# A change to a kernel

A Trainium2 kernel in Tile. Each change is traced through the code before it is run; then its result is given, and at the end why.

## The inputs

From the reference program:

~~~python
D_MODEL = 1024
BATCH = 1
SEQ = 512
DEPTH = 2
DEC_BATCH = 1
DEC_SEQ = 256
PAST_LEN = 128
GRID_W = 64
N_EVEN = (DEPTH + 1) // 2
N_ODD = DEPTH // 2
S5_WIDTH = D_MODEL // 2
S5_GROUP = 16
S5_GROUPS = S5_WIDTH // S5_GROUP
S5_STATE = 64
DT_MIN = 1e-3
DT_MAX = 1e-1
NA_HEAD_DIM = 64
NA_HEADS = (D_MODEL // 2) // NA_HEAD_DIM
NA_WIDTH = NA_HEADS * NA_HEAD_DIM
NA_ROWS_MAX = 8
NA_COLS = 16
EVEN_IN = S5_WIDTH + 3 * NA_WIDTH
EVEN_MIX = S5_WIDTH + NA_WIDTH
GQA_HEAD_DIM = 64
GQA_HEADS = D_MODEL // GQA_HEAD_DIM
GQA_KV_HEADS = GQA_HEADS // 4
GQA_GROUP = GQA_HEADS // GQA_KV_HEADS
WINDOW = 128
BLOCK = 128
ODD_IN = (GQA_HEADS + 2 * GQA_KV_HEADS) * GQA_HEAD_DIM
ODD_MIX = GQA_HEADS * GQA_HEAD_DIM
T5_BUCKETS = 32
T5_MAX_DIST = 128
D_FF = 2816
RMS_EPS = 1e-6
NEG_INF = -1e30
kernel_name = 'hybrid_s5_natten_swa_encoder'
~~~

The reference program's inputs, by name, type and shape:

~~~text
x_prompt: float32 [1, 512, 1024]
x_sample: float32 [1, 256, 1024]
norm_ffn: float32 [2, 2, 1024]
w_ffn_gate: float32 [2, 2, 1024, 2816]
w_ffn_up: float32 [2, 2, 1024, 2816]
w_ffn_down: float32 [2, 2, 2816, 1024]
norm_mix: float32 [2, 1024]
w_in_even: float32 [1, 1024, 2048]
s5_lam_re: float32 [1, 2, 32, 64]
s5_lam_im: float32 [1, 2, 32, 64]
s5_log_dt: float32 [1, 2, 32]
s5_b_re: float32 [1, 2, 32, 64, 16]
s5_b_im: float32 [1, 2, 32, 64, 16]
s5_c_re: float32 [1, 2, 32, 16, 64]
s5_c_im: float32 [1, 2, 32, 16, 64]
s5_d: float32 [1, 512]
s5_w_glu: float32 [1, 512, 512]
s5_b_glu: float32 [1, 512]
na_rpb: float32 [1, 8, 15, 31]
w_out_even: float32 [1, 1024, 1024]
w_in_odd: float32 [1, 1024, 1536]
gqa_sink: float32 [1, 16]
w_out_odd: float32 [1, 1024, 1024]
t5_table: float32 [32, 16]
norm_final: float32 [1024]
~~~

## The kernel

This version passes the check below. Parts that the changes do not touch are left out, as marked.

~~~python
# ... lines 1 to 6 stand in the diff
from concourse import mybir
from concourse.masks import make_identity
F32 = mybir.dt.float32
F32R = mybir.dt.float32r
I32 = mybir.dt.int32
AF = mybir.ActivationFunctionType
# ... lines 13 to 15 left out
P = 128
DM = 1024
KM = DM // P
NP, NS = 512, 256
NT = NP + NS
DFF = 2816
NF = DFF // P
# ... lines 23 to 27 left out
NCH = NT // CH
NCP = NP // CH
G = 32
TILES = [4, 5, 0, 1, 2, 3]
# ... lines 32 to 37 left out
class Trunk:
    def __init__(self, ctx, tc, a, y_p, y_s):
        self.tc, self.nc, self.a, self.y_p, self.y_s = tc, tc.nc, a, y_p, y_s
        nc = self.nc
        self.cp = ctx.enter_context(tc.tile_pool(name="cp", bufs=1))
        self.xp = ctx.enter_context(tc.tile_pool(name="xp", bufs=1))
        self.wp = ctx.enter_context(tc.tile_pool(name="wp", bufs=1))
        self.pp = ctx.enter_context(tc.tile_pool(name="pp", bufs=8, space=PSUM))
        self.dp = ctx.enter_context(tc.tile_pool(name="dp", bufs=1, space=DRAM))
        self.ident = self.cp.tile([P, P], F32, name="ident")
        make_identity(nc, self.ident)
        warm = self.cp.tile([P, 1], F32, name="one")
        nc.vector.memset(warm, 1.0)
        nc.scalar.activation(warm, warm, AF.Sqrt)
        self.one = warm
        self.x = [self.xp.tile([P, DM], F32, name=f"x{t}", tag=f"x{t}") for t in range(6)]
        self.queue = deque()
        self.look = 4
        self.stream = self.weights()
    def warm(self, after):
        w = self.cp.tile([P, 1], F32, tag="warm", name="warm", bufs=2)
        self.nc.scalar.activation(w, after, AF.Sqrt, bias=self.one, scale=0.0)
    def ps(self):
        return self.pp.tile([P, 512], F32, tag="ps", name="ps")
    def raw(self, src=None):
        r = self.wp.tile([P, 1024], F32, tag="raw", name="raw", bufs=7)
        if src is not None:
            self.nc.sync.dma_start(r, src)
        return r
    def big(self, shape, dt=F32, name="big"):
        return self.wp.tile(shape, dt, tag="big", name=name, bufs=9)
    def split(self, hl, lo, src):
        nc = self.nc
# ... lines 71 to 77 stand in the diff
        v = self.nc.vector
        def block(n, *at):
            r = self.raw(self.a[n][at])
# ... lines 81 to 97 stand in the diff
            v.tensor_add(s1, a21, a22)
            v.tensor_sub(a21, a11, a21)
# ... lines 100 to 130 stand in the diff
        yield from fast(0)
        for f in [0, 1, 2, 3] + [4 + e + h for h in range(4) for e in (8, 0, 4)]:
            yield from block("w_in_even", f)
        yield from out("w_out_even", 1, 0)
        for f in range(2):
            yield from block("s5_wg", f)
        for kb, half in ((1, 1), (0, 0), (0, 1)):
            yield from out("w_out_even", kb, half)
        yield from fast(1)
        yield from fast(2)
        for f in (8, 9):
            yield from block("w_in_odd", f)
        for e in range(2):
            yield from block("w_v_odd", e)
        for f in range(8):
            yield from block("w_in_odd", f)
        for kb, half in ((0, 0), (0, 1), (1, 0), (1, 1)):
            yield from out("w_out_odd", kb, half)
        yield from fast(3)
    def fetch(self, n):
        while len(self.queue) < n:
            w = next(self.stream, None)
            if w is None:
                return
            self.queue.append(w)
    def take(self, *key):
        self.fetch(1)
        k, w = self.queue.popleft()
        assert k == key, (k, key)
        self.fetch(self.look)
        return w
    def norm_half(self, t, out):
        ss = self.cp.tile([P, 4], F32, tag="ss", name="ss", bufs=6)
        self.nc.scalar.activation(out[:, 0:512], self.x[t][:, 0:512], AF.Square, accum_out=ss[:, 0:1])
        self.nc.gpsimd.tensor_scalar(ss[:, 1:2], ss[:, 0:1], 1.0 / DM, EPS, ALU.mult, ALU.add)
        return ss
    def norm_rows(self, t, gb, out, ss, parts=1):
        nc = self.nc
        nc.scalar.activation(out[:, 512:1024], self.x[t][:, 512:1024], AF.Square, accum_out=ss[:, 2:3])
        nc.scalar.activation(ss[:, 3:4], ss[:, 2:3], AF.Sqrt, bias=ss[:, 1:2], scale=1.0 / DM)
        nc.vector.reciprocal(ss[:, 0:1], ss[:, 3:4])
        for e in range(parts):
            c = slice(e * DM // parts, (e + 1) * DM // parts)
            nc.vector.scalar_tensor_tensor(out[:, c], self.x[t][:, c], ss[:, 0:1], gb[:, c], ALU.mult, ALU.mult)
    def gain(self, row):
        gb = self.raw()
        self.nc.sync.dma_start(gb, row.partition_broadcast(P))
        return gb
    def gemm(self, o, w, act, k0, n, kk=range(KM), last=KM - 1):
        for k in kk:
            for j, i in ((0, 0), (0, 1), (1, 0)):
                self.nc.tensor.matmul(o, w[k // 4][:, j, k % 4 * P : (k % 4 + 1) * P], act[i][k // 4][:, k % 4, k0 : k0 + n],
                                      start=k == 0 and (j, i) == (0, 0), stop=k == last and (j, i) == (1, 0))
    def ffn(self, q, norm, tail, extra=None):
        nc = self.nc
        v = nc.vector
        B = norm.B
        H = NT // 2
# ... lines 189 to 198 stand in the diff
                for k in range(4):
                    for j, i in ((0, 0), (0, 1), (1, 0)):
# ... lines 201 to 263 stand in the diff
            rest = norm.rest()
            for s in (norm.turn, g[0], u[0], norm.turn, g[1], u[1], g1[0], u1[0], g1[1], u1[1]):
                s()
            next(rest)
            for z in zip(g[2:], u[2:]):
                if z[0] is not g[2]:
                    next(rest, None)
                for s in z:
# ... lines 272 to 306 stand in the diff
        def step(n):
            if not st:
                if tail:
                    self.warm(act(0, 3)[:, NP - 1 : NP].bitcast(F32))
                    st["t"] = tail()
                st["w"] = [self.take(name, half, 2 * kb + e // 2, e % 2) for e in range(4)]
            t = TILES[n]
            o = self.ps()
            m = 0
            for k in range(4):
                for j, i in ((0, 0), (1, 0), (0, 1)):
                    nc.tensor.matmul(o, act(i, k)[:, t * P : (t + 1) * P], st["w"][k][:, j], start=m == 0, stop=m == 11)
                    m += 1
            xs = self.x[t][:, half * 512 : (half + 1) * 512]
            nc.vector.tensor_add(xs, o, xs)
            if tail:
                st["t"].before(t)
                st["t"].after(t)
        return [lambda n=n: step(n) for n in range(6)]
    def fgemm(self, f, hn, evac, norm=None, kk=KM):
        st = {}
        def part(n, k0, m, ks):
            if not st:
                st["w"] = [self.take(*z) for z in f]
            if ks[0] == 0:
                st["o"] = self.ps()[:, 0:m]
            self.gemm(st["o"], st["w"], hn, k0, m, ks, kk - 1)
            if ks[-1] == kk - 1:
                evac(st["o"], k0, m)
            if n == 0 and norm:
                norm.finish()
        h = kk // 2
        return [lambda: part(0, NP, NS, range(kk)), lambda: part(1, 0, NP, range(h)), lambda: part(2, 0, NP, range(h, kk))]
    def s5_matrices(self, pool, spare):
# ... lines 341 to 347 left out
        keep = [self.raw(), pool.tile([P, 480], F32, name="s5k")]
        R = [self.raw(), spare]
        class Room:
            def __init__(self, *tiles):
                self.at = [[t, 0] for t in tiles]
            def __call__(self, shape=(P, G)):
                n = math.prod(shape[1:])
                r = next(r for r in self.at if r[1] + n <= r[0].shape[1])
# ... lines 356 to 358 left out
                return z.rearrange(f"p ({names}) -> p {names}", **dict(zip("abcde", shape[1:]))) if len(shape) > 2 else z
# ... lines 360 to 391 left out
        (t, k, r, r2), sn, cs = tmp, sm(), sm()
# ... lines 393 to 440 left out
        v.tensor_scalar(ai2[:, 0], abi, -1.0, None, ALU.mult)
# ... lines 442 to 452 left out
        for h in range(2):
            s = slice(16 * h, 16 * h + 16)
            for e in range(2):
# ... lines 456 to 458 left out
                v.tensor_scalar(a8[:, 1, h, e], bi, (-1.0, 1.0)[e], None, ALU.mult)
# ... lines 460 to 475 left out
        def start(q):
            gs = slice(2 * q, 2 * q + 2)
            b, c = bc[q % 2][:, 0], bc[q % 2][:, 1]
            if q + 1 < G // 2:
                load(q + 1)
            pb_ = lambda z, r: z[:, r, gs, :].unsqueeze(3).to_broadcast(shp)
            cb_ = lambda z: z.unsqueeze(2).to_broadcast(shp)
            gp = nc.gpsimd
            n1, n2 = (w1e[:, e * 64 : (e + 1) * 64].rearrange("p (r g c) -> p r g c", r=2, g=2) for e in range(2))
            crb, cib = (z[:, gs].unsqueeze(2).to_broadcast([P, 2, 16]) for z in (cr, ci))
# ... lines 486 to 506 stand in the diff
            c = bc[q % 2][:, 1]
            pt = self.ps()
            w1f = w1.rearrange("p g r t c -> p (g r t c)")
            for e in range(4):
                nc.tensor.transpose(pt[:, e * P : (e + 1) * P], w1f[:, e * P : (e + 1) * P], self.ident)
            nc.scalar.copy(w1e, pt)
            pe, pf = self.ps(), self.ps()
# ... lines 514 to 522 left out
            nc.scalar.copy(ee[:, 0:128], pe[0:64, 0:128])
            nc.scalar.copy(ee[:, 128:240], pf[0:64, 0:112])
            v.scalar_tensor_tensor(ee[:, 112:128], eye, dsk[:, q : q + 1], ee[:, 112:128], ALU.mult, ALU.add)
# ... lines 526 to 529 left out
        load(0)
        for q in range(G // 2 + 1):
            if q:
                finish(q - 1)
                yield
# ... lines 535 to 543 stand in the diff
        yield
    def mixer0(self, norm, tail):
        nc, a = self.nc, self.a
        hn, big = norm.hn, self.big
        Ud = self.dp.tile([CH, G // 8, P, NCH], F32, name="Ud")
        Yd = self.dp.tile([CH, G // 8, P, NCH], F32, name="Yd")
        with ExitStack() as ctx:
            mp = ctx.enter_context(self.tc.tile_pool(name="mix0", bufs=1))
            uT = big([P, 4, CH, NCH], name="uT")
            for f in range(4):
                def evac(o, k0, n, f=f):
                    c0 = k0 // CH
                    nc.scalar.copy(uT[:, f, :, c0 : c0 + n // CH].rearrange("p t n -> p n t"), o.rearrange("p (n t) -> p n t", t=CH))
                weave(self.fgemm(two("w_in_even", f), hn, evac, norm if f == 0 else None))
                nc.sync.dma_start(Ud[:, f].rearrange("t p n -> p t n"), uT[:, f])
            U = big([P, G, NCH], name="U")
# ... lines 560 to 562 left out
            qT, vT = (big([P, 4, NT], name=n) for n in ("qT", "vT"))
            def qkv(h):
                z = {}
                def one(e):
                    def evac(o, k0, n):
                        if e not in z:
                            z[e] = self.raw()[:, :NT] if e else qT[:, h]
                        r = RP if k0 == 0 else RS
                        nc.scalar.activation(z[e][:, k0 : k0 + n].rearrange("p (c r) -> p r c", r=r), o.rearrange("p (r c) -> p r c", r=r),
                                             AF.Copy, scale=GQ if e == 0 else 1.0)
                    return self.fgemm(two("w_in_even", 4 + 4 * e + h), hn, evac)
                def turn():
                    vt = [vT[:, h % 2 * 2 + e].rearrange("p (b n) -> p b n", n=P) for e in range(2)]
                    for e, b in enumerate(range(0, len(NA_V), 3)):
                        pt = self.ps()[:, : 3 * P].rearrange("p (b n) -> p b n", n=P)
                        blk = NA_V[b : b + 3]
                        for c, (k0, nk) in enumerate(blk):
                            nc.tensor.transpose(pt[:nk, c], z[2][:, k0 : k0 + nk], self.ident)
                        o = vt[e // 2][:, e % 2 * 3 : e % 2 * 3 + len(blk)]
                        if all(nk == P for _, nk in blk):
                            nc.scalar.copy(o, pt)
                        else:
                            for c, (_, nk) in enumerate(blk):
                                nc.scalar.copy(o[:nk, c], pt[:nk, c])
                    qs[h] = z[0], z[1], [vt[c // 6][:, c % 6] for c in range(len(NA_V))]
                return one(2) + one(0) + one(1) + [turn]
            def na(h):
                ps, os = {}, {}
                def scores(t):
                    q, k, vt = qs[h]
                    q0, nq, k0, nk = NA_Q[t]
                    s = [self.ps() for _ in range(2)]
                    bi = self.raw()[:, 0:512].rearrange("p (e n) -> p e n", e=2)
                    nc.sync.dma_start(bi[:, :, :nk], a["na_bp"][h, t] if nk == 256 else a["na_bs"][h, t - 4])
                    p = mp.tile([P, 2, 256], F32, tag="nap", name="nap", bufs=2)
                    st = mp.tile([P, 2, 16, 2], F32, tag="nast", name="nast", bufs=4).rearrange("p a b c -> p (a b c)")[:, :6]
# ... lines 599 to 649 left out
            S = []
# ... lines 651 to 666 left out
            def scan(i):
                n = 2 if i < NCH - NCP - 1 else 1
                at = lambda z, j: z[:, :, :, j : j + (n - 1) * NCP + 1 : NCP]
                t1 = [mp.tile([P, 2, 16, 2], F32, tag="t1" if h else "nast", name="t1", bufs=1 if h else 4)[:, :, :, :n] for h in range(2)]
                t2 = [mp.tile([P, 2, 16, 2], F32, tag=f"t2{h}", name="t2", bufs=1)[:, :, :, :n] for h in range(2)]
# ... lines 672 to 678 left out
            def outputs(b):
                if b % 8 == 0:
                    mts[0] = self.raw(self.Md[:, b : b + 8].rearrange("p g n -> p (g n)"))
                w2 = self.raw(self.W2d[:, b : b + 4].rearrange("p g n -> p (g n)"))
                Sh, gb = S[b // 16], b % 16
                s2 = self.raw()[:, : 8 * NCH].rearrange("p (r g n) -> p r g n", r=2, g=4)
                nc.scalar.copy(s2[0:64], Sh[0:64, :, gb : gb + 4])
                nc.vector.tensor_copy(s2[64:P, :, :, 0:NCP], Sh[64:P, :, gb : gb + 4, NCP - 1 :: -1])
                nc.vector.tensor_copy(s2[64:P, :, :, NCP:NCH], Sh[64:P, :, gb : gb + 4, NCH - 1 : NCP - 1 : -1])
                o = self.ps()[:, 0 : 4 * NCH].rearrange("p (g n) -> p g n", g=4)
                for e in range(4):
                    nc.tensor.matmul(o[:, e], mts[0][:, (b % 8 + e) * P : (b % 8 + e + 1) * P], U[:, b + e], start=True, stop=False)
                    for r in range(2):
                        nc.tensor.matmul(o[:, e], w2[:, e * 256 + r * P : e * 256 + (r + 1) * P], s2[:, r, e], start=False, stop=r == 1)
                nc.scalar.copy(U[:, b : b + 4], o)
# ... lines 694 to 702 left out
            ob, gl = ([big([P, 4, NT], F32R, name=f"{n}{i}") for i in range(2)] for n in ("ob", "gl"))
            def part(h):
                z = qs[h][0]
                for z0, n, r in ((0, NP, RP), (NP, NS, RS)):
                    src = z[:, z0 : z0 + n].rearrange("p (c r) -> p r c", r=r)
                    hi, lo = (w[:, h, z0 : z0 + n].rearrange("p (r c) -> p r c", r=r) for w in ob)
                    self.split(hi, lo, src)
# ... lines 710 to 714 left out
            cs.insert(4, lambda: send(0))
            weave(na(3), cs, [lambda h=h: part(h) for h in range(3)])
            part(3)
            send(1)
            yT = big([P, 4, CH, NCH], name="yT")
            g = big([P, 4, NT], name="g")
            for f in range(4):
                nc.sync.dma_start(yT[:, f], Yd[:, f].rearrange("t p n -> p t n"))
                nc.scalar.activation(g[:, f].rearrange("p (n t) -> p n t", t=CH), yT[:, f].rearrange("p t n -> p n t"), AF.Gelu_apprx_tanh)
                self.split(gl[0][:, f], gl[1][:, f], g[:, f])
# ... lines 725 to 727 left out
            yl = [big([P, 4, NT], F32R, name=f"yl{i}") for i in range(2)]
            def gate(f):
                ya = {}
                def evac(o, k0, n):
                    if not ya:
                        ya[0] = self.raw()[:, :NT]
                    sg = ya[0][:, k0 : k0 + n]
                    nc.scalar.activation(sg, o, AF.Sigmoid, bias=bg[:, f : f + 1])
                    nc.vector.tensor_mul(sg, sg, g[:, f, k0 : k0 + n])
                    self.split(yl[0][:, f, k0 : k0 + n], yl[1][:, f, k0 : k0 + n], sg)
                return self.fgemm([("s5_wg", f // 2, f % 2)], [[z] for z in gl], evac, None, 4)
# ... lines 739 to 745 stand in the diff
    def mixer1(self, norm, tail):
        nc, a = self.nc, self.a
        hn = norm.hn
        with ExitStack() as ctx:
            mp = ctx.enter_context(self.tc.tile_pool(name="mix1", bufs=1))
            sk = mp.tile([P, 2, 16], F32, name="sk", tag="sk")
            nc.sync.dma_start(sk[:, 0], a["gqa_sink"])
            nc.vector.tensor_scalar(sk[:, 1], sk[:, 0], -1.0, None, ALU.mult)
            kk = self.big([P, 4, NT], F32R, name="kk")
            V = mp.tile([P, 6, 256], F32, name="V", tag="V")
            halves = slice(0, 64), slice(64, P)
            second = [mp.tile([P, 2, 4, P], F32R, tag=f"ql{i}", name="ql") for i in range(2)]
            for z in second:
                nc.gpsimd.memset(z.bitcast(F32), 0.0)
            pt6, turn = self.big([P, 6, 512], name="pt"), [0]
            qT = [self.big([P, 4, NT], name=f"qT{m}") for m in range(2)]
            def block(f, out, scale):
                def evac(o, k0, n):
                    nc.scalar.activation(out[:, k0 : k0 + n], o, AF.Copy, scale=scale)
                return self.fgemm(two("w_in_odd", f), hn, evac)
# ... lines 766 to 770 left out
            def biases(m):
                z = self.big([P, 8, 384], name="gb")
                nc.sync.dma_start(z, a["gqa_bias"][m])
                return z
            def keys(m):
                def evac(o, k0, n):
                    for e in range(2):
                        r, x = halves[e], halves[1 - e]
                        z = kk[:, 2 * m + e, k0 : k0 + n]
                        nc.scalar.copy(z[r], o[r])
                        nc.vector.tensor_sub(z[x], o[r], z[r].bitcast(F32))
                return self.fgemm(two("w_in_odd", 8 + m), hn, evac, norm if m == 0 else None)
            def att(m, store):
# ... lines 784 to 790 stand in the diff
                        nc.vector.tensor_sub(lo[r, e], q[r], hh[r, e].bitcast(F32))
                        if e:
                            nc.scalar.copy(hh[halves[0], 1], q[r])
                        else:
                            nc.gpsimd.tensor_copy(hh[halves[1], 0], hh[r, 0].bitcast(F32))
                    qq[t] = hh, lo
                def scores(u):
# ... lines 798 to 806 left out
                    st = mp.tile([P, 20], F32, tag="st", name="st", bufs=4)
                    mn, sm, es, rv, tm = (st[:, 4 * e : 4 * e + 4] for e in range(5))
                    ps = []
                    hh = (2 * m + par) * 4
                    for h2 in range(2):
                        p = self.raw()[:, : 2 * 384].rearrange("p (e n) -> p e n", e=2)
                        for e in range(2):
                            h = 2 * h2 + e
                            s = self.ps()
# ... lines 816 to 818 left out
                            nc.vector.tensor_tensor_reduce(p[:, e, :n], s[:, :n], bias[0][:, par * 4 + h, c0 : c0 + n], -1.0,
                                                           sk[:, 1, hh + h : hh + h + 1], ALU.add, ALU.min, mn[:, h : h + 1])
                            nc.scalar.activation(p[:, e, :n], p[:, e, :n], AF.Exp, bias=mn[:, h : h + 1], scale=-1.0, accum_out=sm[:, h : h + 1])
                        ps.append(p)
                    nc.vector.tensor_add(tm, mn, sk[:, 0, hh : hh + 4])
# ... lines 824 to 826 left out
                    for h in range(4):
                        z = ps[h // 2][:, h % 2, :n]
                        nc.vector.tensor_scalar(z, z, rv[:, h : h + 1], None, ALU.mult)
                    pend[u] = ps
                def values(u):
                    (t, kt, nk, c0), par = blocks[u // 2], u % 2
                    ps = pend.pop(u)
                    out = []
                    for j in range(nk):
                        pt = self.ps()
                        for h in range(4):
                            nc.tensor.transpose(pt[:, h * P : (h + 1) * P], ps[h // 2][:, h % 2, j * P : (j + 1) * P], self.ident)
                        z = pt6[:, turn[0] % 6]
                        turn[0] += 1
                        nc.scalar.copy(z, pt)
# ... lines 842 to 845 left out
                    o = self.ps()
# ... lines 847 to 862 left out
            for t in TILES:
                o = self.ps()[:, 0:256]
# ... lines 865 to 868 left out
                nc.scalar.copy(V[:, t], o)
            bias0 = biases(0)
            for f in range(4):
                weave(block(f, qT[0][:, f], GQ))
            def keep(t, o):
                nc.scalar.copy(qT[0][:, :, t * P : (t + 1) * P], o)
            weave([s for f in range(4) for s in block(4 + f, qT[1][:, f], GQ)], att(0, keep))
            ob = [[self.big([P, 4, NT], F32R, name=f"ob{m}{i}") for i in range(2)] for m in range(2)]
            for t in TILES:
                self.split(*(w[:, :, t * P : (t + 1) * P] for w in ob[0]), qT[0][:, :, t * P : (t + 1) * P])
            def store(t, o):
                self.split(*(w[:, :, t * P : (t + 1) * P] for w in ob[1]), o)
            act = [lambda i, k, m=m: ob[m][i][:, k] for m in range(2)]
            self.look = 2
            weave([s for half in range(2) for s in self.out_pass("w_out_odd", 0, half, act[0])], att(1, store))
            weave(self.out_pass("w_out_odd", 1, 0, act[1]))
            weave(self.out_pass("w_out_odd", 1, 1, act[1], tail))
    def run(self, upto=99):
        nc, a = self.nc, self.a
        rows = [("norm_ffn", 0), ("norm_mix", 0), ("norm_ffn", 1), ("norm_ffn", 2), ("norm_mix", 1), ("norm_ffn", 3)][:upto]
        def load(t):
            src = a["x_prompt"][t * P : (t + 1) * P, :] if t < 4 else a["x_sample"][(t - 4) * P : (t - 3) * P, :]
            nc.sync.dma_start(self.x[t], src)
        fast = (0, 2, 3, 5)
        def make(k):
            if k == len(rows):
                return NormOut(self, a["norm_final"][0])
            return (NormS if k in fast else NormT)(self, a[rows[k][0]][rows[k][1]])
# ... lines 897 to 902 left out
        for t in TILES:
            self.norm.before(t)
            self.norm.after(t)
        def tail(k):
            def first_use():
                self.norm = make(k)
                return self.norm
            return first_use
        stages = [lambda n, t: self.ffn(0, n, t, self.s5_matrices), self.mixer0, lambda n, t: self.ffn(1, n, t),
                  lambda n, t: self.ffn(2, n, t), self.mixer1, lambda n, t: self.ffn(3, n, t)]
        for k, s in enumerate(stages[:upto]):
            s(self.norm, tail(k + 1))
def weave(main, *sides):
    done = [0] * len(sides)
    for i, m in enumerate(main):
        m()
        for k, s in enumerate(sides):
# ... lines 920 to 925 stand in the diff
    def __init__(self, k, row):
        self.k, self.gb = k, k.gain(row)
    def before(self, t):
        self.o = self.k.raw()
        self.ss = self.k.norm_half(t, self.o)
    def after(self, t):
        k, o = self.k, self.o
        k.norm_rows(t, self.gb, o, self.ss, 2)
        dst = k.y_p[t * P : (t + 1) * P, :] if t < 4 else k.y_s[(t - 4) * P : (t - 3) * P, :]
        for e in range(2):
            c = slice(e * 512, (e + 1) * 512)
            k.nc.sync.dma_start(dst[:, c], o[:, c])
class NormT:
    late = 2
    def __init__(self, k, row):
        self.k, self.gb = k, k.gain(row)
        self.pend = []
        self.room()
    def room(self):
        self.k.look = 2
        self.hn = [[self.k.big([P, 4, NT], F32R, name=f"hn{i}{h}") for h in range(2)] for i in range(2)]
    def before(self, t):
        self.xs = self.k.raw()
        self.ss = self.k.norm_half(t, self.xs)
    def after(self, t):
        self.k.norm_rows(t, self.gb, self.xs, self.ss)
        self.pend.append((t, self.xs))
        if len(self.pend) > self.late:
            self.turn()
    def turn(self):
        k = self.k
        t, xs = self.pend.pop(0)
        pts = [k.ps() for _ in range(2)]
        for b in range(2):
            for c in range(4):
                k.nc.tensor.transpose(pts[b][:, c * P : (c + 1) * P], xs[:, (4 * b + c) * P : (4 * b + c + 1) * P], k.ident)
        self.keep(t, *(z.rearrange("p (c n) -> p c n", c=4) for z in pts))
    def keep(self, t, *pts):
        for b in range(2):
            self.k.split(*(h[b][:, :, t * P : (t + 1) * P] for h in self.hn), pts[b])
# ... lines 966 to 972 stand in the diff
        self.C = []
    def new(self, *zz):
        for z in zz:
            self.B[z] = self.k.big([P, 2, 4, NT // 2], F32R, name=f"b{z}")
    def hi(self, z, n, src):
        self.k.nc.scalar.copy(self.B[z][:, 0, :, n * P : (n + 1) * P], src)
    def lo(self, z, n, src):
        h, o = (self.B[z][:, i, :, n * P : (n + 1) * P] for i in range(2))
        self.k.nc.vector.tensor_sub(o, src, h.bitcast(F32))
    def keep(self, t, b1, b2):
        k, v = self.k, self.k.nc.vector
        copy = k.nc.scalar.copy
        n = TILES.index(t)
        if n == 0:
            self.B = {}
            self.new("11", "21")
            self.S = [k.big([P, 6, 4, P], name="S1")]
        s1 = self.S[0]
        if n < 3:
            for z, s, b in (("11", s1[:, n], b1), ("21", s1[:, 3 + n], b2)):
                self.hi(z, n, b)
                copy(s, b)
# ... lines 995 to 997 left out
        if n == 0:
            self.new("t1", "t2")
            self.S.append(k.big([P, 6, 4, P], name="S2"))
        if n % 2 == 0:
            self.c = k.raw().rearrange("p (h c n) -> p h c n", h=2, c=4)
        s2 = self.S[1]
        self.C.append(self.c[:, n % 2])
        v.tensor_sub(s1[:, n], b1, s1[:, n])
        v.tensor_sub(s2[:, n], b2, s1[:, n])
        copy(s2[:, 3 + n], b1)
        copy(self.C[n], b2)
        self.hi("t2", n, s2[:, n])
        self.hi("t1", n, s1[:, n])
    def rest(self):
        v = self.k.nc.vector
        s1, s2 = self.S
        for n in range(3):
            v.tensor_sub(s1[:, 3 + n], s1[:, 3 + n], s2[:, n])
            self.lo("t2", n, s2[:, n])
        yield
        for n in range(3):
            self.lo("t1", n, s1[:, n])
        yield
        def part(z, src):
            self.new(z)
# ... lines 1023 to 1035 stand in the diff
    half, exact = 16, 8
    n = np.abs(rel)
    nf = np.maximum(n, 1).astype(np.float32)
    large = exact + (np.log(nf / np.float32(exact)) / np.float32(math.log(128 / exact)) * np.float32(half - exact)).astype(np.int32)
    large = np.minimum(large, half - 1)
    return np.where(rel > 0, half, 0) + np.where(n < exact, n, large)
# ... lines 1042 to 1049 left out
def _layout(i):
# ... lines 1051 to 1056 left out
    for k, n in (("w_gate", "w_ffn_gate"), ("w_up", "w_ffn_up")):
        o[k] = c(i[n].reshape(4, KM, P, NF, P).transpose(0, 3, 2, 1, 4)).reshape(4, NF, P, DM)
    o["w_down"] = c(i["w_ffn_down"].reshape(4, NF, P, DM))
# ... lines 1060 to 1071 left out
    pb, pc = ([i[f"s5_{z}_{e}"][0].transpose(p) for e in ("re", "im")] for z, p in (("b", (0, 2, 1, 3)), ("c", (0, 3, 1, 2))))
# ... lines 1073 to 1080 left out
    take = lambda t: rpb[:, _na_index(t)].reshape(4, 2, P, -1).transpose(0, 2, 1, 3)
    o["na_bp"] = c(np.stack([take(t) for t in range(4)], axis=1))
    o["na_bs"] = c(np.stack([take(t) for t in range(4, 6)], axis=1))
    rel = np.arange(384)[None, :] - P - np.arange(P)[:, None]
    idx = np.where(np.abs(rel) <= 128, _t5_bucket(rel), 32)
    tab = np.concatenate([i["t5_table"], np.full((1, 16), NEG, f)], axis=0)
    o["gqa_bias"] = c(tab[idx].reshape(P, 384, 2, 8).transpose(2, 0, 3, 1))
    o["gqa_sink"] = c(np.repeat(i["gqa_sink"], P, axis=0))
    return o
def kernel(**inputs):
# ... lines 1091 to 1097 stand in the diff
    with tile.TileContext(nc) as tc, ExitStack() as ctx:
        Trunk(ctx, tc, aps, y_p, y_s).run()
    r = _run(nc, [{f"in_{k}": z for k, z in arrays.items()}], core_ids=[0])
    got = r.results[0]
    return got["y_p"].reshape(1, NP, DM), got["y_s"].reshape(1, NS, DM)
~~~

## The check

Each version is built for the chip and then run in the instruction-level simulator with its race detector on. The run must end, and the outputs must be finite and agree with the reference within bounds. A version can fail by a data race, a semaphore race, a deadlock, NaN or inf, wrong values, a read of memory that it has not written, or a refusal by the build. The simulator fills memory that was never written with NaN and refuses most reads of bytes that still belong to an earlier tile. Tile gives a tile its slot at its first write; tiles of one tag take their slots in the order in which the code first writes them, while other ready work may be reordered; a deadlock over slots is found when the kernel is built.

## Change 1, to the kernel above

~~~diff
--- before.py
+++ after.py
@@ -1,6 +1,7 @@
 import math
 from collections import deque
 from contextlib import ExitStack
+from itertools import chain
 import numpy as np
 import concourse.bass as bass
 import concourse.tile as tile
@@ -71,7 +72,7 @@
         nc.scalar.copy(hl, src)
         nc.vector.tensor_sub(lo, src, hl.bitcast(F32))
     def part(self, src):
-        w = self.wp.tile([P, 2, 512], F32R, tag="whl", name="whl", bufs=8)
+        w = self.wp.tile([P, 2, 512], F32R, tag="whl", name="whl", bufs=7)
         self.split(w[:, 0], w[:, 1], src)
         return w
     def weights(self):
@@ -81,17 +82,27 @@
             for e in range(2):
                 yield (n, *at, e), self.part(r[:, e * 512 : (e + 1) * 512])
         def down(q, b):
-            for c in (2 * b, 2 * b + 1):
-                yield from block("w_down", q, c)
-        def head(n, q, b, r1):
-            for e in range(2):
-                yield (n, q, b, f"1{e + 1}"), self.part(r1[:, e * 512 : (e + 1) * 512])
-        def quad(n, q, b, r1=None):
+            k = lambda z: ("w_down", q, b, z)
+            r1, r2 = (self.raw(self.a["w_down"][q, 2 * b + f]) for f in range(2))
+            b11, b12, b21, b22 = r1[:, :512], r1[:, 512:], r2[:, :512], r2[:, 512:]
+            yield k("11"), self.part(b11)
+            t1 = self.wp.tile([P, 512], F32, tag="st", name="st", bufs=2)
+            v.tensor_sub(t1, b12, b11)
+            v.tensor_sub(b12, b22, b12)
+            v.tensor_sub(b11, b22, t1)
+            yield k("t2"), self.part(b11)
+            yield k("t3"), self.part(b12)
+            v.tensor_sub(b12, b21, b11)
+            yield k("t4"), self.part(b12)
+            yield k("21"), self.part(b21)
+            yield k("t1"), self.part(t1)
+            yield k("22"), self.part(b22)
+        def quad(n, q, b):
             k = lambda z: (n, q, b, z)
-            headed, r1 = r1 is not None, self.raw(self.a[n][q, 2 * b]) if r1 is None else r1
+            r1 = self.raw(self.a[n][q, 2 * b])
             a11, a12 = r1[:, :512], r1[:, 512:]
-            if not headed:
-                yield k("11"), self.part(a11)
+            yield k("11"), self.part(a11)
+            yield k("12"), self.part(a12)
             r2 = self.raw(self.a[n][q, 2 * b + 1])
             a21, a22 = r2[:, :512], r2[:, 512:]
             s1 = self.wp.tile([P, 512], F32, tag="st", name="st", bufs=2)
@@ -100,31 +111,20 @@
             v.tensor_sub(a11, s1, a11)
             yield k("s2"), self.part(a11)
             yield k("s1"), self.part(s1)
-            if b < 2:
-                yield k("22"), self.part(a22)
             yield k("s3"), self.part(a21)
-            if not headed:
-                yield k("12"), self.part(a12)
             v.tensor_sub(a12, a12, a11)
             yield k("s4"), self.part(a12)
-            if b > 1:
-                yield k("22"), self.part(a22)
+            yield k("22"), self.part(a22)
         def fast(q):
             both = ("w_gate", "w_up")
-            first = lambda n, b: self.raw(self.a[n][q, b])
-            r = {n: first(n, 0) for n in both}
-            for b in range(2):
-                heads = [head(n, q, b, first(n, 2) if b else r[n]) for n in both]
-                for z in heads * 2:
-                    yield next(z)
-            for z in [quad(n, q, 0, r[n]) for n in both] * 5:
+            first, second = ([quad(n, q, b) for n in both] for b in range(2))
+            for z in first * 2 + second * 2 + first * 5:
                 yield next(z)
             for b in range(1, NF // 2):
-                for n in both:
-                    yield from quad(n, q, b, first(n, 2) if b == 1 else None)
-                    if n == "w_gate":
-                        yield from down(q, b - 1)
-            yield from down(q, NF // 2 - 1)
+                pair = second if b == 1 else [quad(n, q, b) for n in both]
+                yield from woven(b, chain(*pair), down(q, b - 1))
+            for c in (NF - 2, NF - 1):
+                yield from block("w_down", q, c)
         def out(n, kb, half):
             for e in range(2):
                 yield from block(n, half, 2 * kb + e)
@@ -189,10 +189,11 @@
         with ExitStack() as ctx:
             fp = ctx.enter_context(self.tc.tile_pool(name=f"ffn{q}", bufs=1))
             room = self.big([P, 2, 4, H], name="hct")
-            hl = self.big([P, 2, 2, NT], F32R, name="hl")
+            h3 = fp.tile([P, 3, 2, H], F32R, tag="h3", name="h3")
+            hs = {z: h3[:, i] for i, z in enumerate(("11", "12", "22"))}
             extra = extra(fp, room[:, 1, 2:].rearrange("p a n -> p (a n)")) if extra else iter(())
             def ct():
-                return fp.tile([P, H], F32, tag="ct", name="ct", bufs=6)
+                return fp.tile([P, H], F32, tag="ct", name="ct", bufs=5)
             def at(f, t):
                 return room[:, 0, 2 * f + t]
             def prod(o, w, z, first):
@@ -201,63 +202,101 @@
                         nc.tensor.matmul(o, w[:, j, k * P : (k + 1) * P], B[z][:, i, k], start=first and k == 0 and (j, i) == (0, 0),
                                          stop=k == 3 and (j, i) == (1, 0), skip_group_check=True)
             def quad(n, b, use):
-                bank = {}
-                def get(z):
-                    return self.take(n, q, b, z)
+                z = {}
+                def get(k):
+                    return self.take(n, q, b, k)
+                def bank():
+                    return self.ps()[:, :H]
                 def p1():
-                    bank[1] = self.ps()[:, :H]
-                    prod(bank[1], get("11"), "11", True)
-                    bank["p1"] = room[:, 1, (2 if b == 1 else 0) + (n == "w_up")]
-                    nc.scalar.copy(bank["p1"], bank[1])
+                    z["b"] = bank()
+                    prod(z["b"], get("11"), "11", True)
+                    z["p1"] = room[:, 1, (2 if b == 1 else 0) + (n == "w_up")]
+                    nc.scalar.copy(z["p1"], z["b"])
                 def p2():
-                    prod(bank[1], get("12"), "21", False)
-                def u1():
-                    use(0, 0, bank[1])
+                    o = bank()
+                    prod(o, get("12"), "21", True)
+                    v.tensor_add(z["p1"], o, z["p1"])
+                    if b != 1:
+                        use(0, 0, z["p1"])
                 def p6():
-                    bank[2] = self.ps()[:, :H]
-                    prod(bank[2], get("s2"), "t2", True)
-                    bank["u2"] = ct()
-                    v.tensor_add(bank["u2"], bank[2], bank["p1"])
+                    if b == 1:
+                        use(0, 0, z["p1"])
+                    prod(z["b"], get("s2"), "t2", False)
+                    z["u2"] = ct()
+                    nc.scalar.copy(z["u2"], z["b"])
                 def p5():
-                    bank[3] = self.ps()[:, :H]
-                    prod(bank[3], get("s1"), "t1", True)
-                    bank["r5"] = ct()
-                    nc.scalar.copy(bank["r5"], bank[3])
+                    z["c"] = bank()
+                    prod(z["c"], get("s1"), "t1", True)
+                    z["r5"] = ct()
+                    nc.scalar.copy(z["r5"], z["c"])
                 def p7():
-                    prod(bank[2], get("s3"), "t3", False)
-                    u3 = bank["u3"] = ct()
-                    v.tensor_add(u3, bank[2], bank["p1"])
-                    v.tensor_add(bank["r5"], u3, bank["r5"])
-                    use(1, 1, bank["r5"])
+                    prod(z["b"], get("s3"), "t3", False)
+                    v.tensor_add(z["r5"], z["b"], z["r5"])
+                    use(1, 1, z["r5"])
                 def p3():
-                    prod(bank[3], get("s4"), "22", False)
-                    u2 = bank["u2"]
-                    v.tensor_add(u2, bank[3], u2)
-                    use(0, 1, u2)
+                    prod(z["c"], get("s4"), "22", False)
+                    v.tensor_add(z["u2"], z["c"], z["u2"])
+                    use(0, 1, z["u2"])
                 def p4():
-                    prod(bank[2], get("22"), "t4", False)
-                    p1 = bank["p1"]
-                    v.tensor_add(p1, bank[2], p1)
-                    use(1, 0, p1)
-                def p4_alone():
-                    bank[4] = self.ps()[:, :H]
-                    prod(bank[4], get("22"), "t4", True)
-                def p7_after():
-                    p7()
-                    v.tensor_add(bank["p1"], bank[4], bank["u3"])
-                    use(1, 0, bank["p1"])
-                if b < 2:
-                    return p1, p2, u1, p6, p5, p4_alone, p7_after, p3
-                return p1, p6, p5, p7, p2, u1, p3, p4
+                    prod(z["b"], get("22"), "t4", False)
+                    use(1, 0, z["b"])
+                return [p1, p2, p6, p5, p7, p3, p4]
             def gate(f, t, o):
                 nc.scalar.activation(at(f, t), o, AF.Silu)
-            def up(f, t, o):
-                v.tensor_mul(at(f, t), o, at(f, t))
-                self.split(hl[:, f, 0, t * H : (t + 1) * H], hl[:, f, 1, t * H : (t + 1) * H], at(f, t))
+            def put(z, src):
+                self.split(hs[z][:, 0], hs[z][:, 1], src)
+            def up(b):
+                last = b == NF // 2 - 1
+                sums = {}
+                def use(f, t, o):
+                    h = at(f, t)
+                    v.tensor_mul(h, o, h)
+                    if (f, t) != (0, 1):
+                        put(f"{t + 1}{f + 1}", h)
+                    if (f, t) == ((1, 0) if b == 0 else (0, 1)):
+                        h = at(0, 1)
+                        if "s1" not in hs:
+                            hb = self.big([P, 4, 2, H], F32R, name="hl")
+                            hs.update({f"s{i + 1}": hb[:, i] for i in range(4)})
+                        if last:
+                            hs["21"] = hs["s1"]
+                            put("21", h)
+                            return
+                        sums.update(s1=ct(), s2=ct())
+                        v.tensor_add(sums["s1"], h, at(1, 1))
+                        v.tensor_sub(h, at(0, 0), h)
+                        v.tensor_sub(sums["s2"], sums["s1"], at(0, 0))
+                        put("s2", sums["s2"])
+                        put("s3", h)
+                        put("s1", sums["s1"])
+                    if (f, t) == (1, 0) and not last:
+                        v.tensor_sub(at(1, 0), at(1, 0), sums["s2"])
+                        put("s4", at(1, 0))
+                return use
+            def down(b):
+                z = {}
+                def step(h, w, bank, first, i, j):
+                    w = self.take("w_down", q, b, w)
+                    for n in range(3):
+                        if first:
+                            z[bank, n] = self.ps()
+                        o = z[bank, n]
+                        for m, (a, c) in enumerate(((0, 0), (1, 0), (0, 1))):
+                            nc.tensor.matmul(o, hs[h][:, c, n * P : (n + 1) * P], w[:, a], start=first and m == 0, stop=m == 2,
+                                             skip_group_check=True)
+                        xs = self.x[TILES[3 * i + n]][:, j * 512 : (j + 1) * 512]
+                        if (i, j) == (1, 0) or (i, j, n) == (0, 0, 0):
+                            v.scalar_tensor_tensor(xs, o, 0.5, xs, ALU.mult, ALU.add)
+                        else:
+                            y = fp.tile([P, 512], F32, tag="y", name="y", bufs=5)
+                            nc.scalar.activation(y, o, AF.Copy, scale=0.5)
+                            nc.gpsimd.dma_start(xs, y, accum_op=ALU.add)
+                return [lambda s=s: step(*s) for s in (
+                    ("11", "11", "b", True, 0, 0), ("s2", "t2", "b", False, 0, 1), ("s3", "t3", "b", False, 1, 1),
+                    ("22", "t4", "b", False, 1, 0), ("12", "21", "a", True, 0, 0), ("s1", "t1", "c", True, 1, 1),
+                    ("s4", "22", "c", False, 0, 1))]
             def pair(b):
-                return quad("w_gate", b, gate), quad("w_up", b, up)
-            hs = [[hl[:, f, i] for i in range(2)] for f in range(2)]
-            pos = {t: n for n, t in enumerate((4, 5, 0, 1, 2, 3))}
+                return quad("w_gate", b, gate), quad("w_up", b, up(b))
             g, u = pair(0)
             g1, u1 = pair(1)
             self.look = 4
@@ -272,35 +311,35 @@
                     s()
             for b in range(1, NF // 2):
                 g, u = (z[2:] for z in (g1, u1)) if b == 1 else pair(b)
-                middle = self.rows(hs, q, b - 1, pos)
-                if b == NF // 2 - 1:
-                    middle.insert(0, lambda: self.warm(at(1, 0)[:, 0:1]))
-                for s in (*g, *middle, *u):
+                for s in woven(b, g + u, iter(down(b - 1))):
                     s()
                     if b > 1:
                         next(extra, None)
-            for s in self.rows(hs, q, NF // 2 - 1, pos, tail):
+            for _ in extra:
+                pass
+            self.warm(at(1, 0)[:, 0:1])
+            act = lambda f, i, n: hs[f"{n // 3 + 1}{f + 1}"][:, i, n % 3 * P : (n % 3 + 1) * P]
+            for s in self.rows(act, q, tail):
                 s()
-    def rows(self, hs, q, b, pos, tail=None):
+    def rows(self, act, q, tail):
         nc = self.nc
         st = {}
-        def step(t):
+        def step(n):
+            t = TILES[n]
             if not st:
-                st["t"] = tail and tail()
-                st["w"] = [[self.take("w_down", q, c, e) for e in range(2)] for c in (2 * b, 2 * b + 1)]
+                st["t"] = tail()
+                st["w"] = [[self.take("w_down", q, c, e) for e in range(2)] for c in (NF - 2, NF - 1)]
             for half in range(2):
                 o = self.ps()
-                for n, (h, w) in enumerate(zip(hs, st["w"])):
+                for f, w in enumerate(st["w"]):
                     for j, i in ((0, 0), (1, 0), (0, 1)):
-                        nc.tensor.matmul(o, h[i][:, pos[t] * P : (pos[t] + 1) * P], w[half][:, j],
-                                         start=n == 0 and (j, i) == (0, 0), stop=n == len(hs) - 1 and (j, i) == (0, 1))
+                        nc.tensor.matmul(o, act(f, i, n), w[half][:, j], start=f == 0 and (j, i) == (0, 0), stop=f == 1 and (j, i) == (0, 1))
                 xs = self.x[t][:, half * 512 : (half + 1) * 512]
                 nc.vector.scalar_tensor_tensor(xs, o, 0.5, xs, ALU.mult, ALU.add)
-                if tail and half == 0:
+                if half == 0:
                     st["t"].before(t)
-            if tail:
-                st["t"].after(t)
-        return [lambda t=t: step(t) for t in TILES]
+            st["t"].after(t)
+        return [lambda n=n: step(n) for n in range(6)]
     def out_pass(self, name, kb, half, act, tail=None):
         nc = self.nc
         st = {}
@@ -486,21 +525,29 @@
             for r in range(2):
                 gp.tensor_mul(n1[:, r], b[:, r], crb)
                 gp.tensor_mul(n2[:, r], b[:, 1 - r], cib)
+            yield
             gp.tensor_sub(bb[:, 0, :2], n1[:, 0], n2[:, 0])
             gp.tensor_add(bb[:, 1, :2], n1[:, 1], n2[:, 1])
             gp.tensor_scalar(cn, c[:, 1], -1.0, None, ALU.mult)
+            yield
             gp.tensor_mul(m1, cb_(c[:, 0]), pb_(P2, 0))
             gp.tensor_mul(m2, cb_(cn), pb_(P2, 1))
+            yield
             gp.tensor_add(w2[:, :, 0], m1, m2)
             gp.tensor_mul(m1, cb_(cn), pb_(P2, 0))
+            yield
             gp.tensor_mul(m2, cb_(c[:, 0]), pb_(P2, 1))
             gp.tensor_sub(w2[:, :, 1], m1, m2)
+            yield
             gp.tensor_mul(m1, cb_(bb[:, 0, :2]), pb_(P1, 0))
             gp.tensor_mul(m2, cb_(bb[:, 1, :2]), pb_(P1, 1))
+            yield
             gp.tensor_sub(w1[:, :, 0], m1, m2)
             gp.tensor_mul(m1, cb_(bb[:, 0, :2]), pb_(P1, 1))
+            yield
             gp.tensor_mul(m2, cb_(bb[:, 1, :2]), pb_(P1, 0))
             gp.tensor_add(w1[:, :, 1], m1, m2)
+            yield
         def finish(q):
             gs = slice(2 * q, 2 * q + 2)
             nc.gpsimd.dma_start(self.W2d[:, gs, :], w2.rearrange("p g r t c -> p g (r t c)"))
@@ -535,9 +582,7 @@
                 yield
                 store(q - 1)
             if q < G // 2:
-                start(q)
-                for _ in range(8):
-                    yield
+                yield from start(q)
         for t_ in range(CH):
             nc.sync.dma_start(self.Md[t_ * 16 : (t_ + 1) * 16],
                               self.Ed[:, 0:16, (7 - t_) * 16 : (7 - t_) * 16 + P].rearrange("g c n -> c g n"))
@@ -739,7 +784,6 @@
             self.look = 3
             for f in range(4):
                 weave(gate(f))
-            self.look = 4
             weave(self.out_pass("w_out_even", 1, 1, lambda i, k: ob[i][:, k]))
             weave(self.out_pass("w_out_even", 0, 0, lambda i, k: yl[i][:, k]))
             weave(self.out_pass("w_out_even", 0, 1, lambda i, k: yl[i][:, k], tail))
@@ -784,7 +828,7 @@
                 bias, pend, pts, qq = [] if m else [bias0], {}, [], {}
                 def queries(t):
                     q = qT[m][:, :, t * P : (t + 1) * P]
-                    hh = self.wp.tile([P, 2, 512], F32R, tag="whl", name="whl", bufs=8).rearrange("p e (h n) -> p e h n", h=4)
+                    hh = self.wp.tile([P, 2, 512], F32R, tag="whl", name="whl", bufs=7).rearrange("p e (h n) -> p e h n", h=4)
                     lo = second[len(qq) % 2]
                     for e, r in enumerate(halves):
                         nc.scalar.copy(hh[r, e], q[r])
@@ -920,6 +964,12 @@
             while done[k] < round((i + 1) * len(s) / len(main)):
                 s[done[k]]()
                 done[k] += 1
+def woven(b, main, side):
+    at = (1, 2, 4, 5, 7, 8, 9) if b == 1 else (1, 3, 5, 7, 9, 11, 13)
+    for i, m in enumerate(main, 1):
+        yield m
+        if i in at:
+            yield next(side)
 def two(n, f):
     return [(n, f, e) for e in range(2)]
 class NormOut:
@@ -966,7 +1016,7 @@
     def finish(self):
         while self.pend:
             self.turn()
-        self.k.look = 4
+        self.k.look = 3
 class NormS(NormT):
     def room(self):
         self.k.look = 2
@@ -1023,13 +1073,13 @@
             for n in range(3):
                 self.hi(z, n, src(n))
                 self.lo(z, n, src(n))
-        part("t4", lambda n: s1[:, 3 + n])
-        yield
         for n in range(3):
             v.tensor_sub(s2[:, 3 + n], self.C[n], s2[:, 3 + n])
         part("t3", lambda n: s2[:, 3 + n])
         yield
         part("22", lambda n: self.C[n])
+        yield
+        part("t4", lambda n: s1[:, 3 + n])
         yield
 GQ = 0.125
 def _t5_bucket(rel):
@@ -1091,7 +1141,7 @@
     import concourse.bacc as _bacc
     from concourse.bass_utils import run_bass_kernel_spmd as _run
     arrays = _layout({k: np.asarray(v) for k, v in inputs.items()})
-    nc = _bacc.Bacc("TRN2", target_bir_lowering=False, num_devices=1, dynamic_dma_scratch_size=8192)
+    nc = _bacc.Bacc("TRN2", target_bir_lowering=False, num_devices=1, dynamic_dma_scratch_size=2048)
     aps = {k: nc.dram_tensor(f"in_{k}", z.shape, mybir.dt.from_np(z.dtype), kind="ExternalInput").ap() for k, z in arrays.items()}
     y_p = nc.dram_tensor("y_p", (NP, DM), F32, kind="ExternalOutput").ap()
     y_s = nc.dram_tensor("y_s", (NS, DM), F32, kind="ExternalOutput").ap()
~~~

### Trace

1. The diff, hunk by hunk.
 - `chain` is imported; `whl` goes 8 to 7, also in `queries`.
 - `down` yields seven Winograd parts per pair of rows and takes a `st` tile.
 - `quad` and `fast` get a new order. The last two w_down rows stay plain blocks.
 - `ffn`: `hl` is replaced by `h3` [P,3,2,384] and a late `hb` in tag `big`; `ct` goes 6 to 5; banks `b` and `c` per quad; new `put`, `up(b)`, `down(b)` and tag `y` (5 x 2048 B); SWDGE accumulate into `x`.
 - `rows` handles only the last pair. `start` becomes a generator. A `look=4` goes; `finish` sets 3.
 - `rest` builds t3, 22, t4. The DMA scratch goes 8192 to 2048.

2. Do keys meet `assert k == key`? `first * 2 + second * 2 + first * 5` gives g/u 11, g/u 12 for b=0, the same for b=1, then s2, s1, s3, s4, 22 for b=0. The kernel runs g[0],u[0],g[1],u[1],g1[0],u1[0],g1[1],u1[1], then zipped p6,p5,p7,p3,p4, taking s2,s1,s3,s4,22. Equal. At b=1 both sides have 10 main items with sides after 1,2,4,5,7,8,9; at b=2..10 both have 14, with sides after the odd ones. Side keys are 11,t2,t3,t4,21,t1,22 in both. `next(side)` is called seven times on seven items. The last block keys `(w_down,q,c,e)` match `rows`.

3. Is the algebra of `down` right? T1=B12-B11; `b12` becomes B22-B12=T3; `b11` becomes B22-T1=T2; then `b12` becomes B21-T2, the negative of T4, so it is added. Bank b holds P1 to (0,0), P1+P6 to (0,1), +P7 to (1,1), -P4 term to (1,0). Bank a holds P2 to (0,0). Bank c holds P5 to (1,1), P5+P3 to (0,1). These are the Winograd sums for all four blocks. The first matmul has `start`; later ones add, where its bits remain set, as the Trainium skill's PSUM page says. Each product has a whole bank, so no second group clears it.

4. Are S1 to S4 right and present? `at(f,t)` holds H with row t and column f. s1=H21+H22, `h`=H11-H21, s2=s1-H11, S4=H12-s2. At b=0 the trigger is (1,0), last of the four, so all blocks exist. At b>=1 it is (0,1), after (0,0) and (1,1), and S4 follows at (1,0). b=1's gate overwrites `at(0,0)` only in p6, after b=0 has finished; its p1 sits in `room[:,1,2:]`, which the S5 spare takes from b=2 on. No operand is lost.

5. Does `up(b)` overwrite `hs` before `down(b-1)` reads it? For b>=2, 11 is put at main 9 (read after 1), 22 at 12 (read after 7), s2,s3,s1 at 13 (s1 read after 11), 12 and s4 at 14 (read after 9 and 13). For b=1: 11 at 6 (read after 1), 22 at 8 (after 5), sums at 9 (s1 after 8), 12 and s4 at 10 (after 7 and 9). At b=10, `21` reuses s1 at main 13, after its last read. `rows` then finds 11, 21, 12, 22 all written.

6. New quad: b is P1, then U2 copied to `u2`, then U3; `r5` gets U3+P5; c gets P5+P3 added to `u2`; p4 leaves U3 with the P4 term. That gives (1,1), (0,1), (1,0) as before. Each vector instruction has one PSUM input. `rest` yields t2 low, t1 low, t3, 22, t4, one before each of p6,p5,p7,p3,p4 as needed.

7. PSUM slots: at b>=2 the held banks are at most quad b and c plus three of `down`, five; p2 adds one briefly, and the S5 `pt` or `pe`,`pf` at most three at a moment, none needing a later slot to finish. At b=0, four b banks and two c make six. During b=1, two b, one c and three down make six. Eight suffice.

8. Tag `big`, nine slots: room, 11, 21, S1, t1, t2, S2, t3, 22 make nine. S2's last read is the t3 part, so t4 gets its slot; S1's last read is t4, and `hb`, written at b=0's (1,0), gets that one.

9. Tag `raw`, seven slots: C uses two, four first rows are held, g0's second row is the seventh, and u0's second row waits. C is released by the 22 part, which needs only vector and scalar work on written tiles and free `big` slots, not u0's row. From b=2 at most five weight rows live beside the two of S5. Tag `st`: one quad sum and T1 overlap, exactly two. `ct`: four at b=0.

10. `whl` with seven: `rows` calls `tail()` first, which sets look 2, so four plus two; for `NormOut` the stream is empty. `out_pass` in mixer0 has four plus three. In mixer1's `att(1)`, four plus two leave one for `hh`; could two be needed together? `scores` of one tile reads only its own `hh`, so a waiting next `hh` cannot hold back its release. This costs time only.

11. The accumulate is issued from gpsimd, which the Trainium skill's DMA page requires. That page also warns that an accumulating DMA beside another access of its bytes loses writes. Here y and `xs` are ordinary tiles, so Tile's dependencies order each DMA against the vector adds and the next DMA on the same half tile. The destination names each element once. 128 rows give eight rows per engine, little for the smaller ring.

12. `start` has eight yields, as the old loop did; `for _ in extra` drains it before mixer0.

13. SBUF in bytes for ffn(0): big 9x12288=110592; raw 28672; whl 28672; st 4096; x 24576; together 196608. cp is about 800. h3 9216, ct 7680, y 10240, s5k 1920 add 29056. The total is 226464. The Trainium skill's SBUF page gives 229376 active; less 2048 scratch leaves about 227,200, so about 700 remain. Further S5 pool tiles, if any, stand in left-out lines, so this sum cannot be closed. The change adds 13824 and frees 6144.

14. Weighing: order, algebra, slot lifetimes and banks close. The riskiest new access is the SWDGE accumulate into `x`, closed by the tracked `xs` and `y` tiles of `nc.gpsimd.dma_start(xs, y, accum_op=ALU.add)`. The remaining doubt is space in ffn(0), a build refusal. The forecast is a pass.

Verdict before the run: it passes the check (chance of passing: 77 in 100).

### Result

The version passed the check. It also gave the right result on a Trainium2 chip.

## Why change 1 passed

A near version deadlocked:

~~~text
DeadlockException: Deadlock detected!
Tile bt4_614 (needed by I-615, InstTensorCopy from kernel.py::1025) is waiting for a slot of tag 'big' of pool 'wp' (bufs=9); all of that tag's slots are held by S1_143, b11_141, b21_142, b22_551, bt1_216, bt2_217, bt3_508, hct_229, hl_602.
Tile whl_913 (needed by I-914, InstTensorCopy from kernel.py::72) is waiting for a slot of tag 'whl' (without tag= or offset=, a tile's tag is its name) of pool 'wp' (bufs=7); all of that tag's slots are held by whl_515, whl_532, whl_720, whl_803, whl_834, whl_870, whl_892.
[cut]
~~~

From that version to this one (the hunks that bear on the fault; 2 others are left out):

~~~diff
--- before.py
+++ after.py
@@ -217,6 +217,9 @@
                     prod(o, get("12"), "21", True)
                     v.tensor_add(z["p1"], o, z["p1"])
-                    use(0, 0, z["p1"])
+                    if b != 1:
+                        use(0, 0, z["p1"])
                 def p6():
+                    if b == 1:
+                        use(0, 0, z["p1"])
                     prod(z["b"], get("s2"), "t2", False)
                     z["u2"] = ct()
@@ -251,5 +254,6 @@
                     if (f, t) != (0, 1):
                         put(f"{t + 1}{f + 1}", h)
-                    if (f, t) == (0, 1):
+                    if (f, t) == ((1, 0) if b == 0 else (0, 1)):
+                        h = at(0, 1)
                         if "s1" not in hs:
                             hb = self.big([P, 4, 2, H], F32R, name="hl")
@@ -267,6 +271,6 @@
                         put("s1", sums["s1"])
                     if (f, t) == (1, 0) and not last:
-                        v.tensor_sub(h, h, sums["s2"])
-                        put("s4", h)
+                        v.tensor_sub(at(1, 0), at(1, 0), sums["s2"])
+                        put("s4", at(1, 0))
                 return use
             def down(b):
@@ -961,11 +965,10 @@
                 s[done[k]]()
                 done[k] += 1
-def woven(main, n, side, m):
-    done = 0
-    for i in range(n):
-        yield next(main)
-        while done < round((i + 1) * m / n):
+def woven(b, main, side):
+    at = (1, 2, 4, 5, 7, 8, 9) if b == 1 else (1, 3, 5, 7, 9, 11, 13)
+    for i, m in enumerate(main, 1):
+        yield m
+        if i in at:
             yield next(side)
-            done += 1
 def two(n, f):
     return [(n, f, e) for e in range(2)]
~~~

The tightest place is tag `big`, with nine slots. During block 0 the held tiles are `hct`, `b11`, `b21`, `bt1`, `bt2`, `S1`, `S2`, `bt3` and `b22`. The `t3` part reads `S2` last, so one slot comes free. `S1` is read last by `part("t4", lambda n: s1[:, 3 + n])`.

In the near version `up` first wrote `hl` at `(f, t) == (0, 1)`, in `p3`. The last `next(rest)`, which builds `t4`, comes only before `p4`. So `hl_602` took the slot of `S2`. `bt4_614` then needed the slot of `S1_143`, and `S1_143` could be released only after the copies into `bt4_614`. The message lists the nine tiles named above with `hl_602` in the place of `S2`, and `S1_143` is among them.

The line `if (f, t) == ((1, 0) if b == 0 else (0, 1)):` moves the first write of `hl` into `p4`, after `t4`. `t4` takes the slot of `S2`, `S1` is freed, and `hl` follows. The `whl` wait is likely a consequence.

By the code, the near version would also have written `at(0, 0)` and part `11` for block 1 before block 0 had used them, and would have overwritten `s4` before `down(0)` read it (not run). The `if b != 1:` guard and the table `(1, 2, 4, 5, 7, 8, 9)` prevent that.

The trace in hindsight. The forecast was right. Step 8 decided it: `t4` gets the slot of `S2`, then `hb` that of `S1`, which is the order whose reverse deadlocked. Steps 4 and 5 close the two value hazards around block 1, and their positions recount correctly. Step 13 rested on left-out S5 tiles and on taking the scratch as 2048 bytes per partition; its printed terms recount to 226464. The result settles that open doubt: the build found room. It also settles the slot doubts of steps 9 and 10 for the built order. The chip run gave the right result with the accumulating DMAs of step 11; the simulator alone would not show that.

To carry over. When a change adds a late tile to a full tag, list the holders at its first write and compare that write with every other pending first write. A tile must not take the last free slot ahead of one whose own writes release the next slot, unless its own slot comes free without them.
